# A change to a kernel

A Trainium2 kernel in Tile for eight cores. Each change is traced through the code before it is run; then its result is given, and at the end why.

## The inputs

From the reference program:

~~~python
D_MODEL = 1024
BATCH = 1
SEQ = 1024
DEPTH = 1
RMS_EPS = 1e-6
SSD_D_INNER = 2 * D_MODEL
SSD_HEADDIM = 64
SSD_N_HEADS = SSD_D_INNER // SSD_HEADDIM
SSD_N_GROUPS = 4
SSD_D_STATE = 128
SSD_CONV = 4
SSD_CHUNK = 128
SSD_CONV_DIM = SSD_D_INNER + 2 * SSD_N_GROUPS * SSD_D_STATE
MLSTM_N_HEADS = 4
MLSTM_D_V = 2 * D_MODEL
MLSTM_D_QK = D_MODEL
MLSTM_HEAD_V = MLSTM_D_V // MLSTM_N_HEADS
MLSTM_HEAD_QK = MLSTM_D_QK // MLSTM_N_HEADS
MLSTM_CONV = 4
MLSTM_CHUNK = 128
D_FF = -(-(8 * D_MODEL) // (3 * 256)) * 256
IN_SPLITS = (SSD_D_INNER,
             SSD_CONV_DIM,
             SSD_N_HEADS,
             2 * MLSTM_D_QK,
             MLSTM_D_V,
             MLSTM_D_V,
             2 * MLSTM_N_HEADS,
             2 * D_MODEL)
D_IN_PROJ = sum(IN_SPLITS)
kernel_name = "hybrid_ssd_mlstm_gated_adaln_block"
_first_inputs = setup_float32
_narrow_inputs = setup_float32
~~~

The reference program's inputs, by name, type and shape, before any split over the cores:

~~~text
x: bfloat16 [1, 1024, 1024]
c: bfloat16 [1, 1024]
w_ada: bfloat16 [1, 1024, 6144]
b_ada: bfloat16 [1, 6144]
w_in: bfloat16 [1, 1024, 13352]
ssd_conv_w: bfloat16 [1, 4, 3072]
ssd_conv_b: bfloat16 [1, 3072]
ssd_dt_bias: bfloat16 [1, 32]
ssd_a_log: bfloat16 [1, 32]
ssd_d: bfloat16 [1, 32]
ssd_norm_w: bfloat16 [1, 2048]
mlstm_conv_w: bfloat16 [1, 4, 2048]
mlstm_conv_b: bfloat16 [1, 2048]
mlstm_if_bias: bfloat16 [1, 8]
mlstm_norm_w: bfloat16 [1, 2048]
w_branch_ssd: bfloat16 [1, 2048, 1024]
w_branch_mlstm: bfloat16 [1, 2048, 1024]
w_out: bfloat16 [1, 1024, 1024]
w_ffn_in: bfloat16 [1, 1024, 5632]
w_ffn_out: bfloat16 [1, 2816, 1024]
final_norm_w: bfloat16 [1024]
~~~

## The kernel

This version passes the check below.

~~~python
import math
from contextlib import ExitStack
import concourse.bass as bass
import concourse.tile as tile
from concourse import mybir
from concourse.kernels.custom_comms import mesh
from concourse.replica_groups import get_cc_xor_peer_info
BF = mybir.dt.bfloat16
F32 = mybir.dt.float32
ALU = mybir.AluOpType
AF = mybir.ActivationFunctionType
ALL = [list(range(8))]
EPS = 1e-6
N1, N2, N3, N4 = 3, 10, 12, 12
ARENA = 176 * 1024
dt_bytes = {BF: 2, F32: 4}
LN16 = math.log(16.0)
C_Z, C_XS, C_B, C_C, C_DT = 0, 2048, 4096, 4608, 5120
C_Q, C_K, C_V, C_O, C_IF, C_G = 5152, 6176, 7200, 9248, 11296, 11304
def input_shard_spec():
    return {}
def kernel(tc, ins, outs):
    nc = tc.nc
    V, S, P, T = nc.vector, nc.scalar, nc.gpsimd, nc.tensor
    ds = bass.ds
    es = ExitStack()
    E = mybir.EngineType
    ENG = {E.PE, E.Activation, E.DVE, E.Pool}
    def route(arm, rank):
        info = get_cc_xor_peer_info(arm.logical, (arm.logical % 8) ^ rank, node_id_4=arm.node_id_4)
        return dict(pid=info.peer_pid, routing_id=info.peer_routing_id, dma_engine_mask=info.peer_dma_mask)
    def engines_between(arm, src, dst):
        base = arm.logical - arm.logical % 8
        info = get_cc_xor_peer_info(base + src, src ^ dst, node_id_4=arm.node_id_4)
        return bin(info.peer_dma_mask).count("1")
    es.enter_context(tc.manual_schedule(engines={E.SP}))
    man = tc.manual_schedule(engines=ENG)
    man.__enter__()
    pid = nc.sync.partition_id()
    const = es.enter_context(tc.sbuf_pool(name="const", bufs=1))
    mix2 = es.enter_context(tc.sbuf_pool(name="mix2", bufs=2))
    mix3 = es.enter_context(tc.sbuf_pool(name="mix3", bufs=3))
    arena = es.enter_context(tc.sbuf_pool(name="arena", bufs=1))
    pp = es.enter_context(tc.psum_pool(name="pp", bufs=3))
    ptr = es.enter_context(tc.psum_pool(name="ptr", bufs=2))
    psm = es.enter_context(tc.psum_pool(name="psm", bufs=3))
    held = {}
    def place(size, top=False):
        spans = sorted(held.values())
        edges = [(0, 0)] + spans + [(ARENA, ARENA)]
        holes = [(a[1], b[0]) for a, b in zip(edges, edges[1:]) if b[0] - a[1] >= size]
        if not holes:
            return None
        return holes[-1][1] - size if top else holes[0][0]
    def at(name, shape, dt, top=False):
        n = dt_bytes[dt]
        for d in shape[1:]:
            n *= d
        n = -(-n // 32) * 32
        off = place(n, top)
        assert off is not None, (name, n, sorted((v, k) for k, v in held.items()))
        held[name] = (off, off + n)
        return arena.tile(list(shape), dt, name=name, offset=off)
    def rel(*names):
        for name in names:
            del held[name]
    def mm(shape=(128, 512), dt=F32, name="mm"):
        return pp.tile(list(shape), dt, name="mm", tag="mm")
    def sm(shape=(128, 512), dt=F32):
        return psm.tile(list(shape), dt, name="sm", tag="sm")
    def trp(shape=(128, 8, 128), dt=BF):
        return ptr.tile(list(shape), dt, name="tr", tag="tr")
    w_in = ins["w_in"][0].rearrange("(k p) c -> p k c", p=128)
    w_ada = ins["w_ada"][0].rearrange("(k p) c -> p k c", p=128)
    crow8 = const.tile([8, 128], BF, name="crow8")
    nc.sync.dma_start(out=crow8[:], in_=ins["c"][0].rearrange("(k p) -> k p", p=128))
    wada1 = at("wada1", [128, 8, 256], BF)
    nc.sync.dma_start(out=wada1[:], in_=w_ada[:, :, ds(pid * 256, 256)])
    bada = at("bada", [1, 768], BF)
    nc.sync.dma_start(out=bada[:, 0:256], in_=ins["b_ada"][:, ds(pid * 256, 256)])
    x_sb = at("x_sb", [128, 8, 1024], BF)
    xv = ins["x"][0].rearrange("(c p) d -> p c d", p=128)
    for c in range(0, 8, 2):
        nc.sync.dma_start(out=x_sb[:, c:c + 2, :], in_=xv[:, c:c + 2, :])
    identf = const.tile([128, 128], F32, name="identf")
    P.memset(identf[:], 0.0)
    P.affine_select(out=identf[:], in_=identf[:], pattern=[[-1, 128]], compare_op=ALU.not_equal, fill=1.0, base=0, channel_multiplier=1)
    ident = const.tile([128, 128], BF, name="ident")
    V.tensor_copy(ident[:], identf[:])
    nhalf = const.tile([128, 8], F32, name="nhalf")
    P.memset(nhalf[:], -0.5)
    onesf = const.tile([128, 128], F32, name="onesf")
    P.memset(onesf[:], 1.0)
    ones = const.tile([128, 128], BF, name="ones")
    P.memset(ones[:], 1.0)
    triuf = const.tile([128, 128], F32, name="triuf")
    P.affine_select(out=triuf[:], in_=onesf[:], pattern=[[1, 128]], compare_op=ALU.is_ge, fill=0.0, base=0, channel_multiplier=-1)
    triu = const.tile([128, 128], BF, name="triu")
    V.tensor_copy(triu[:], triuf[:])
    strict = const.tile([128, 128], BF, name="strict")
    P.affine_select(out=strict[:], in_=onesf[:], pattern=[[-1, 128]], compare_op=ALU.is_ge, fill=0.0, base=-1, channel_multiplier=1)
    nl16 = const.tile([128, 1], F32, name="nl16")
    P.memset(nl16[:], -LN16)
    cps = trp((128, 8))
    T.transpose(cps[:], crow8[:], ident[0:8, 0:8])
    cact = const.tile([128, 8], BF, name="cact")
    S.activation(cact[:], cps[:], AF.Silu)
    m1 = sm((1, 256))
    for k in range(8):
        T.matmul(m1[:], lhsT=cact[:, k:k + 1], rhs=wada1[:, k, :], start=k == 0, stop=k == 7)
    mrow1 = at("mrow1", [1, 256], F32)
    V.tensor_add(mrow1[:], m1[:], bada[:, 0:256])
    mall1 = at("mall1", [8, 256], F32)
    mesh.tile_mesh_allgather_device(tc, mall1[:], mrow1[:], "R p f -> S (R p) f", replica_groups=ALL)
    gate = const.tile([1, 4], F32, name="gate")
    nc.sync.dma_start(out=gate[0:1, 0:1], in_=mrow1[0:1, 0:1])
    def load_w(name, segs, n):
        t = at(name, [128, 8, n], BF)
        o = 0
        for off, w in segs:
            nc.sync.dma_start(out=t[:, :, o:o + w], in_=w_in[:, :, ds(off, w)])
            o += w
        return t
    hd = pid // 2
    par = pid % 2
    wv6 = load_w("wv6", [(C_V + pid * 256, 256), (C_DT + pid * 4, 4), (C_IF + 4 + hd, 1), (C_IF + hd, 1)], 262)
    prow = const.tile([1, 16], BF, name="prow")
    nc.sync.dma_start(out=prow[:, 0:4], in_=ins["ssd_dt_bias"][:, ds(pid * 4, 4)])
    nc.sync.dma_start(out=prow[:, 4:5], in_=ins["mlstm_if_bias"][:, ds(4 + hd, 1)])
    nc.sync.dma_start(out=prow[:, 5:6], in_=ins["mlstm_if_bias"][:, ds(hd, 1)])
    nc.sync.dma_start(out=prow[:, 6:10], in_=ins["ssd_a_log"][:, ds(pid * 4, 4)])
    drow = const.tile([1, 4], BF, name="drow")
    nc.sync.dma_start(out=drow[:], in_=ins["ssd_d"][:, ds(pid * 4, 4)])
    wbc = load_w("wbc", [(C_B + par * 512 + hd * 128, 128)], 128)
    cw = at("cw", [5, 5, 128], BF)
    cwf = cw[:].rearrange("t b c -> t (b c)")
    for (wsrc, off, b0, n) in ((ins["mlstm_conv_w"][0], par * 1024 + hd * 256, 0, 256), (ins["ssd_conv_w"][0], pid * 256, 256, 256),
                               (ins["ssd_conv_w"][0], 2048 + par * 512 + hd * 128, 512, 128)):
        nc.sync.dma_start(out=cwf[0:4, b0:b0 + n], in_=wsrc[:, ds(off, n)])
    for (bsrc, off, b0, n) in ((ins["mlstm_conv_b"], par * 1024 + hd * 256, 0, 256), (ins["ssd_conv_b"], pid * 256, 256, 256),
                               (ins["ssd_conv_b"], 2048 + par * 512 + hd * 128, 512, 128)):
        nc.sync.dma_start(out=cwf[4:5, b0:b0 + n], in_=bsrc[:, ds(off, n)])
    wqk = load_w("wqk", [(C_Q + par * 1024 + hd * 256, 256)], 256)
    wxs = load_w("wxs", [(C_XS + pid * 256, 256)], 256)
    wada2 = at("wada2", [128, 8, 512], BF)
    nc.sync.dma_start(out=wada2[:], in_=w_ada[:, :, ds(2048 + pid * 512, 512)])
    nc.sync.dma_start(out=bada[:, 256:768], in_=ins["b_ada"][:, ds(2048 + pid * 512, 512)])
    fnrow = at("fnrow", [1, 1024], BF)
    nc.sync.dma_start(out=fnrow[:], in_=ins["final_norm_w"][:].unsqueeze(0))
    nrow = at("nrow", [32, 128], BF)
    nc.sync.dma_start(out=nrow[0:16, :], in_=ins["ssd_norm_w"][0].rearrange("(k p) -> k p", p=128))
    nc.sync.dma_start(out=nrow[16:32, :], in_=ins["mlstm_norm_w"][0].rearrange("(k p) -> k p", p=128))
    wzo = load_w("wzo", [(C_Z + pid * 256, 256), (C_O + pid * 256, 256)], 512)
    wg = load_w("wg", [(C_G + pid * 256, 256)], 256)
    xown = const.tile([128, 1024], BF, name="xown")
    nc.sync.dma_start(out=xown[:], in_=ins["x"][0, ds(pid * 128, 128), :])
    ssx = const.tile([128, 8], F32, name="ssx")
    rsx = const.tile([128, 8], F32, name="rsx")
    sqa = at("sqa", [128, 1024], BF)
    sqv = at("sqv", [128, 1024], BF)
    dgx = at("dgx", [128, 8, 128], BF)
    def stats(c, on_dve):
        if on_dve:
            V.scalar_tensor_tensor(sqv[:], x_sb[:, c, :], 1.0, x_sb[:, c, :], op0=ALU.mult, op1=ALU.mult, accum_out=ssx[:, c:c + 1])
        else:
            S.activation(sqa[:], x_sb[:, c, :], AF.Square, accum_out=ssx[:, c:c + 1])
    def rstd_x(hf):
        hs = slice(4 * hf, 4 * hf + 4)
        V.tensor_scalar(rsx[:, hs], ssx[:, hs], 1.0 / 1024, EPS, op0=ALU.mult, op1=ALU.add)
        P.tensor_tensor(rsx[:, hs], rsx[:, hs], nhalf[:, 0:4], op=ALU.pow)
    def diag_x(hf):
        for c in range(4 * hf, 4 * hf + 4):
            V.tensor_scalar(dgx[:, c, :], ident[:], rsx[:, c:c + 1], None, op0=ALU.mult)
    hT = [at("hT%d" % hf, [128, 8, 512], BF) for hf in range(2)]
    def x_t(hf, k):
        tp = mm((128, 4, 128)) if k % 2 else trp((128, 4, 128), F32)
        for j in range(4):
            T.matmul(tp[:, j, :], lhsT=x_sb[:, 4 * hf + j, k * 128:(k + 1) * 128], rhs=dgx[:, 4 * hf + j, :], start=True, stop=True)
        return tp[:].rearrange("p c t -> p (c t)")
    def x_evac(hf, k, tpf, on_dve):
        dst = hT[hf][:, k, :]
        if on_dve:
            V.tensor_scalar(dst, tpf, sc1[:, k:k + 1], sh1[:, k:k + 1], op0=ALU.mult, op1=ALU.add)
        else:
            S.activation(dst, tpf, AF.Identity, scale=sc1[:, k:k + 1], bias=sh1[:, k:k + 1])
    for c in range(4):
        stats(c, c % 2 == 1)
    rstd_x(0)
    diag_x(0)
    mps = sm((128, 2, 8))
    for j in range(2):
        T.transpose(mps[:, j, :], mall1[:, j * 128:(j + 1) * 128], identf[0:8, 0:8])
    sh1 = const.tile([128, 8], F32, name="sh1")
    V.tensor_copy(sh1[:].rearrange("p (r j) -> p j r", j=2), mps[:, :, 0:4])
    sc1 = const.tile([128, 8], F32, name="sc1")
    V.tensor_scalar(sc1[:].rearrange("p (r j) -> p j r", j=2), mps[:, :, 4:8], 1.0, None, op0=ALU.add)
    stats(4, False)
    stats(5, True)
    stats(6, False)
    for k in range(8):
        x_evac(0, k, x_t(0, k), k % 2 == 0)
        if k == 1:
            stats(7, False)
            rstd_x(1)
        if k == 4:
            diag_x(1)
    for k in range(8):
        x_evac(1, k, x_t(1, k), k % 2 == 0)
    pbc = sm((128, 16))
    T.matmul(pbc[:, 0:10], lhsT=ones[0:1, :], rhs=prow[:, 0:10], start=True, stop=True)
    par = const.tile([128, 16], F32, name="par")
    V.tensor_copy(par[:, 0:10], pbc[:, 0:10])
    dbc = sm((128, 4))
    T.matmul(dbc[:], lhsT=ones[0:1, :], rhs=drow[:], start=True, stop=True)
    dcol = const.tile([128, 4], F32, name="dcol")
    V.tensor_copy(dcol[:], dbc[:])
    rel("wada1", "x_sb", "mrow1", "mall1", "sqa", "sqv", "dgx")
    wbs = ins["w_branch_ssd"][0].rearrange("(k p) c -> p k c", p=128)
    wbm = ins["w_branch_mlstm"][0].rearrange("(k p) c -> p k c", p=128)
    wou = ins["w_out"][0].rearrange("(k p) c -> p k c", p=128)
    wfi = ins["w_ffn_in"][0].rearrange("(k p) c -> p k c", p=128)
    wfo = ins["w_ffn_out"][0].rearrange("(k p) c -> p k c", p=128)
    plan = [(wbs[:, 4 * i:4 * i + 4, :], 4, 1024) for i in range(4)]
    plan += [(wbm[:, 4 * i:4 * i + 4, :], 4, 1024) for i in range(4)]
    plan += [(wou[:, 4 * i:4 * i + 4, :], 4, 1024) for i in range(2)]
    for j in range(6):
        n = 512 if j < 5 else 256
        plan += [(wfi[:, :, j * 512:j * 512 + n], 8, n), (wfi[:, :, 2816 + j * 512:2816 + j * 512 + n], 8, n)]
    for q in range(6):
        nb = 4 if q < 5 else 2
        plan += [(wfo[:, 4 * q:4 * q + nb, :], nb, 1024)]
    wtiles = []
    done = [0]
    def pump(cap):
        while len(wtiles) < len(plan) and len(wtiles) - done[0] < cap:
            i = len(wtiles)
            src, a, b = plan[i]
            if place(a * b * 2, True) is None:
                return
            t = at("w%d" % i, [128, a, b], BF, True)
            nc.sync.dma_start(out=t[:], in_=src)
            wtiles.append(t)
    def used(n=1, cap=N4):
        for _ in range(n):
            rel("w%d" % done[0])
            done[0] += 1
        pump(cap)
    pump(N1)
    vext = [at("vext%d" % hf, [128, 4, 257], BF) for hf in range(2)]
    for t in vext:
        P.memset(t[:, :, 256:257], 1.0)
    raw6 = at("raw6", [128, 8, 6], F32)
    for c in range(8):
        ps = mm()
        for k in range(8):
            T.matmul(ps[:, 0:262], lhsT=hT[c // 4][:, k, c % 4 * 128:c % 4 * 128 + 128], rhs=wv6[:, k, :], start=k == 0, stop=k == 7)
        S.copy(vext[c // 4][:, c % 4, 0:256], ps[:, 0:256])
        V.tensor_tensor(raw6[:, c, :], ps[:, 256:262], par[:, 0:6], op=ALU.add)
    mine = at("mine", [128, 3, 1024], BF)
    pair = at("pair", [128, 2, 3, 1024], BF)
    xsT = at("xsT", [128, 2, 1024], BF)
    qT = [pair[:, 0, b, :] for b in range(2)]
    kT = [pair[:, 1, b, :] for b in range(2)]
    bT, cT = pair[:, 0, 2, :], pair[:, 1, 2, :]
    blocks = [(wbc, 0, 4, mine[:, 2, :]), (wqk, 0, 0, mine[:, 0, :]), (wqk, 1, 1, mine[:, 1, :]),
              (wxs, 0, 2, xsT[:, 0, :]), (wxs, 1, 3, xsT[:, 1, :])]
    cwc = const.tile([128, 5, 6], F32, name="cwc")
    dgc = at("dgc", [128, 5, 4, 128], BF)
    pres = [at("pre%d" % i, [128, 1028], BF) for i in range(5)]
    for t in pres:
        P.memset(t[:, 0:4], 0.0)
    nwc = const.tile([128, 32], F32, name="nwc")
    diagd = const.tile([128, 2, 128], BF, name="diagd")
    def conv_params():
        cwp = trp((128, 5, 6))
        for b in range(5):
            T.transpose(cwp[:, b, 0:5], cw[:, b, :], ident[0:5, 0:5])
        V.tensor_copy(cwc[:, :, 0:5], cwp[:, :, 0:5])
        for (_, _, ci, _) in blocks:
            P.affine_select(out=dgc[:, ci], in_=cwc[:, ci, 0:4].unsqueeze(2).broadcast_to([128, 4, 128]),
                            pattern=[[0, 4], [1, 128]], compare_op=ALU.is_equal, fill=0.0, base=0, channel_multiplier=-1)
        P.affine_select(out=diagd[:].rearrange("p b (j e) -> p (b j) e", e=64), in_=dcol[:].unsqueeze(2).broadcast_to([128, 4, 64]),
                        pattern=[[0, 2], [64, 2], [1, 64]], compare_op=ALU.is_equal, fill=0.0, base=0, channel_multiplier=-1)
    def proj_block(i):
        wt, bi, ci, dst = blocks[i]
        pre = pres[i]
        for hf in range(2):
            ps = mm()
            for k in range(8):
                T.matmul(ps[:], lhsT=wt[:, k, bi * 128:(bi + 1) * 128], rhs=hT[hf][:, k, :], start=k == 0, stop=k == 7)
            V.tensor_copy(pre[:, 4 + hf * 512:4 + (hf + 1) * 512], ps[:])
    def conv_dve(i):
        wt, bi, ci, dst = blocks[i]
        pre = pres[i]
        acc = at("acc%d" % i, [128, 1024], BF)
        tmp = at("tmp%d" % i, [128, 1024], BF)
        V.tensor_scalar(acc[:], pre[:, 4:1028], cwc[:, ci, 3:4], cwc[:, ci, 4:5], op0=ALU.mult, op1=ALU.add)
        V.tensor_scalar(tmp[:], pre[:, 2:1026], cwc[:, ci, 1:2], None, op0=ALU.mult)
        V.tensor_add(acc[:], acc[:], tmp[:])
        V.scalar_tensor_tensor(acc[:], pre[:, 3:1027], cwc[:, ci, 2:3], acc[:], op0=ALU.mult, op1=ALU.add)
        V.scalar_tensor_tensor(acc[:], pre[:, 1:1025], cwc[:, ci, 0:1], acc[:], op0=ALU.mult, op1=ALU.add)
        S.activation(dst, acc[:], AF.Silu)
    def conv_block(i):
        wt, bi, ci, dst = blocks[i]
        pre = pres[i]
        for hf in range(2):
            ps = trp((128, 512), F32)
            for s in range(4):
                T.matmul(ps[:], lhsT=dgc[:, ci, s, :], rhs=pre[:, 1 + s + hf * 512:513 + s + hf * 512], start=s == 0, stop=s == 3)
            S.activation(dst[:, hf * 512:(hf + 1) * 512], ps[:], AF.Silu, bias=cwc[:, ci, 4:5])
    A = TOT = None
    coef = const.tile([128, 5], F32, name="coef")
    V.memset(coef[:, 4:5], -1.0)
    ab = at("ab", [128, 8, 5], F32)
    sp5 = at("sp5", [128, 8, 5], F32)
    l5 = at("l5", [128, 8, 5], F32)
    cum = at("cum", [128, 2, 8, 5], F32)
    A, TOT = cum[:, 0], cum[:, 1]
    dec = at("dec", [128, 8, 4], F32)
    expA = at("expA", [128, 8, 4], F32)
    expT = at("expT", [128, 8, 4], F32)
    lft = at("lft", [128, 8], F32)
    z8 = at("z8", [128, 8], F32)
    bg = at("bg", [128, 8], F32)
    u = at("u", [128, 8], F32)
    mrow = at("mrow", [1, 1024], F32)
    mc = at("mc", [128, 8], F32)
    mend = at("mend", [128, 9], F32)
    dtm = at("dtm", [128, 8, 128], BF)
    wib = at("wib", [128, 8, 128], BF)
    wst = at("wst", [128, 8], F32)
    spc = at("spc", [128, 8], F32)
    emt = at("emt", [128, 8], F32)
    gma = [at("gma%d" % hf, [128, 4, 4, 128], BF) for hf in range(2)]
    vw = [at("vw%d" % hf, [128, 4, 257], BF) for hf in range(2)]
    V.memset(z8[:], 0.0)
    V.memset(mend[:, 0:1], 0.0)
    def gs1():
        S.activation(coef[:, 0:4], par[:, 6:10], AF.Exp)
        V.tensor_scalar(coef[:, 0:4], coef[:, 0:4], -1.0, None, op0=ALU.mult)
        t5 = raw6[:, :, 0:5]
        V.tensor_scalar(raw6[:, :, 4:5], raw6[:, :, 4:5], -1.0, None, op0=ALU.mult)
        V.scalar_tensor_tensor(ab[:], t5, -1.0, t5, op0=ALU.mult, op1=ALU.max)
        S.activation(ab[:], ab[:], AF.Exp, scale=-1.0)
        S.activation(ab[:], ab[:], AF.Ln, bias=1.0)
        V.scalar_tensor_tensor(sp5[:], t5, 0.0, ab[:], op0=ALU.max, op1=ALU.add)
        V.tensor_tensor(l5[:], sp5[:], coef[:].unsqueeze(1).broadcast_to([128, 8, 5]), op=ALU.mult)
    def gs2():
        cps2 = sm((128, 80))
        l5f = l5[:].rearrange("p c h -> p (c h)")
        T.matmul(cps2[:, 0:40], lhsT=triuf[:], rhs=l5f, start=True, stop=True)
        T.matmul(cps2[:, 40:80], lhsT=onesf[:], rhs=l5f, start=True, stop=True)
        V.tensor_copy(cum[:].rearrange("p a c h -> p (a c h)"), cps2[:])
        V.tensor_copy(lft[:], TOT[:, :, 4])
        V.tensor_tensor_scan(bg[:], lft[:], z8[:], 0.0, op0=ALU.add, op1=ALU.add)
        V.tensor_sub(bg[:], bg[:], lft[:])
        V.tensor_add(bg[:], bg[:], A[:, :, 4])
        V.tensor_sub(u[:], raw6[:, :, 5], bg[:])
        V.tensor_sub(dec[:], TOT[:, :, 0:4], A[:, :, 0:4])
        S.activation(dec[:], dec[:], AF.Exp)
        V.tensor_mul(dec[:], dec[:], sp5[:, :, 0:4])
        S.activation(expA[:], A[:, :, 0:4], AF.Exp)
        S.activation(expT[:], TOT[:, :, 0:4], AF.Exp)
    def gs_dr():
        for c in range(8):
            P.affine_select(out=gma[c // 4][:, c % 4], in_=l5[:, c, 0:4].unsqueeze(2).broadcast_to([128, 4, 128]),
                            pattern=[[0, 4], [1, 128]], compare_op=ALU.is_ge, fill=0.0, base=0, channel_multiplier=-1)
    def gs_dm(cs):
        for c in cs:
            gmf = gma[c // 4][:, c % 4].rearrange("p h l -> p (h l)")
            dm = sm()
            T.matmul(dm[:], lhsT=strict[:], rhs=gmf, start=True, stop=True)
            S.activation(gmf, dm[:], AF.Exp)
    def gs3():
        for hf in range(2):
            up = sm((1, 512))
            for j in range(4):
                T.transpose(up[:, j * 128:(j + 1) * 128], u[:, hf * 4 + j:hf * 4 + j + 1], identf[:])
            V.tensor_tensor_scan(mrow[:, hf * 512:(hf + 1) * 512], up[:], z8[0:1, 0:1].broadcast_to([1, 512]),
                                 0.0 if hf == 0 else mrow[:, 511:512], op0=ALU.max, op1=ALU.max)
    def gs4():
        mcp = sm((128, 8))
        for c in range(8):
            T.matmul(mcp[:, c:c + 1], lhsT=mrow[:, c * 128:(c + 1) * 128], rhs=onesf[0:1, 0:1], start=True, stop=True)
        V.tensor_copy(mc[:], mcp[:])
        for hf in range(2):
            mb = sm((128, 4, 128))
            T.matmul(mb[:].rearrange("p a b -> p (a b)"), lhsT=onesf[0:1, :], rhs=mrow[:, hf * 512:(hf + 1) * 512], start=True, stop=True)
            dtf = at("dtf%d" % hf, [128, 4, 128], F32)
            V.tensor_copy(mend[:, 1 + hf * 4:5 + hf * 4], mb[:, :, 127])
            for j in range(4):
                c = hf * 4 + j
                V.tensor_scalar(dtf[:, j, :], mb[:, j, :], u[:, c:c + 1], 0.0, op0=ALU.subtract, op1=ALU.max)
                S.activation(wib[:, c, :], mb[:, j, :], AF.Exp, scale=-1.0, bias=mend[:, c:c + 1])
            S.activation(dtm[:, hf * 4:hf * 4 + 4, :], dtf[:], AF.Exp, scale=-1.0, bias=nl16[:])
        P.affine_select(out=dtm[:], in_=dtm[:], pattern=[[0, 8], [1, 128]], compare_op=ALU.is_ge, fill=0.0, base=0, channel_multiplier=-1)
        V.tensor_sub(wst[:], u[:], mend[:, 1:9])
        S.activation(wst[:], wst[:], AF.Exp, bias=nl16[:])
        V.tensor_sub(spc[:], mend[:, 0:8], mend[:, 1:9])
        S.activation(spc[:], spc[:], AF.Exp)
        V.tensor_add(emt[:], bg[:], mc[:])
        S.activation(emt[:], emt[:], AF.Exp, scale=-1.0)
        for c in range(7):
            V.tensor_scalar(vw[c // 4][:, c % 4, :], vext[c // 4][:, c % 4, :], wst[:, c:c + 1], None, op0=ALU.mult)
    mall2 = at("mall2", [8, 512], F32)
    sh2 = const.tile([128, 8], F32, name="sh2")
    sc2 = const.tile([128, 8], F32, name="sc2")
    gbc = at("gbc", [128, 3, 1024], BF)
    def mod2a():
        m2 = sm((1, 512))
        for k in range(8):
            T.matmul(m2[:], lhsT=cact[:, k:k + 1], rhs=wada2[:, k, :], start=k == 0, stop=k == 7)
        mrow2 = at("mrow2", [1, 512], F32)
        V.tensor_add(mrow2[:], m2[:], bada[:, 256:768])
        mesh.tile_mesh_allgather_device(tc, mall2[:], mrow2[:], "R p f -> S (R p) f", replica_groups=ALL)
    def mod2b():
        mps2 = sm((128, 4, 8))
        for j in range(4):
            T.transpose(mps2[:, j, :], mall2[:, j * 128:(j + 1) * 128], identf[0:8, 0:8])
        V.tensor_copy(sh2[:].rearrange("p (r j) -> p j r", j=4), mps2[:, :, 2:4])
        V.tensor_scalar(sc2[:].rearrange("p (r j) -> p j r", j=4), mps2[:, :, 4:6], 1.0, None, op0=ALU.add)
        nps = sm((128, 32), BF)
        T.transpose(nps[:], nrow[:], ident[0:32, 0:32])
        V.tensor_copy(nwc[:, 0:16], nps[:, 0:16])
        V.tensor_scalar(nwc[:, 16:32], nps[:, 16:32], 0.5, None, op0=ALU.mult)
        gb = at("gb", [8, 512], BF)
        V.tensor_copy(gb[:], mall2[:])
        for i in range(2):
            for hf in range(2):
                ps = sm()
                r = (0, 6)[i] + hf
                T.matmul(ps[:], lhsT=ident[0:8, r:r + 1].broadcast_to([8, 128]), rhs=gb[:], start=True, stop=True)
                S.activation(gbc[:, i, hf * 512:(hf + 1) * 512], ps[:], AF.Copy, scale=(0.5, 1.0)[i])
        for hf in range(2):
            ps = sm()
            T.matmul(ps[:], lhsT=ones[0:1, :], rhs=fnrow[:, hf * 512:(hf + 1) * 512], start=True, stop=True)
            S.copy(gbc[:, 2, hf * 512:(hf + 1) * 512], ps[:])
    cbm = at("cbm", [128, 8, 128], BF)
    def cb_all():
        for hf in range(2):
            cb = sm((128, 4, 128))
            for j in range(4):
                c = hf * 4 + j
                T.matmul(cb[:, j, :], lhsT=bT[:, c * 128:(c + 1) * 128], rhs=cT[:, c * 128:(c + 1) * 128], start=True, stop=True)
            V.tensor_tensor(cbm[:, hf * 4:hf * 4 + 4, :], cb[:], triu[:].unsqueeze(1).broadcast_to([128, 4, 128]), op=ALU.mult)
    def exchange():
        with tc.collective(replica_groups=ALL, shared_outs=[pair[:]], sems=1, stream="pair") as cc:
            for arm in tc.SwitchCoreId([E.Pool]):
                r = arm.logical % 8
                for to in (r ^ 1, r):
                    cc.remote_dma(pair[:, r % 2], mine[:], remote_sem=cc.sems[0], **route(arm, to))
                n = engines_between(arm, r ^ 1, r) + engines_between(arm, r, r)
                cc.wait_inc(cc.sems[0], n, acquire=[pair[:]])
    gs1()
    gs_dr()
    proj_block(0)
    conv_params()
    gs2()
    proj_block(1)
    gs3()
    gs_dm(range(8))
    gs4()
    proj_block(2)
    proj_block(3)
    conv_block(0)
    conv_block(1)
    conv_block(2)
    rel("dtf0", "dtf1", "mrow")
    conv_dve(3)
    proj_block(4)
    exchange()
    mod2a()
    conv_dve(4)
    man.__exit__(None, None, None)
    cb_all()
    qs = at("qs", [128, 2, 8, 128], BF)
    for b in range(2):
        V.tensor_mul(qs[:, b].rearrange("p c l -> p (c l)"), qT[b], wib[:].rearrange("p c l -> p (c l)"))
    rel("wib", "dgc", "pre0", "pre1", "pre2", "pre3", "pre4", "mine", "wv6", "wbc", "wxs", "wqk", "cw")
    rel("acc3", "tmp3", "acc4", "tmp4", "bada", "wada2", "mrow2")
    ysend = at("ysend", [128, 8, 258], BF)
    gsend = at("gsend", [128, 8, 256], BF)
    msend = at("msend", [128, 8, 258], BF)
    hst = at("hst", [128, 256], F32)
    hstb = at("hstb", [128, 256], BF)
    cst = at("cst", [128, 2, 257], F32)
    cstb = at("cstb", [128, 2, 257], BF)
    st = {}
    print("MAP", sorted((v[0]//1024, (v[1]-v[0])/1024, k) for k, v in held.items() if v[1]-v[0]>900)); pump(N2); print(len(wtiles))
    def stage0(c):
        cs = slice(c * 128, (c + 1) * 128)
        zo = mm()
        for k in range(8):
            T.matmul(zo[:], lhsT=hT[c // 4][:, k, c % 4 * 128:c % 4 * 128 + 128], rhs=wzo[:, k, :], start=k == 0, stop=k == 7)
        zs = mix2.tile([128, 256], BF, name="zs")
        S.activation(zs[:], zo[:, 0:256], AF.Silu)
        to = mix3.tile([128, 256], BF, name="to")
        S.activation(to[:], zo[:, 256:512], AF.Tanh, scale=0.5)
        tp = trp()
        T.transpose(tp[:, 0, :], xsT[:, 0, cs], ident[:])
        T.transpose(tp[:, 1, :], xsT[:, 1, cs], ident[:])
        T.transpose(tp[:, 2, :], bT[:, cs], ident[:])
        T.transpose(tp[:, 3, :], kT[0][:, cs], ident[:])
        T.transpose(tp[:, 4, :], kT[1][:, cs], ident[:])
        bk = mix3.tile([128, 5, 128], BF, name="bk")
        S.copy(bk[:], tp[:, 0:5, :])
        xv = bk[:, 0:2, :].rearrange("p b (h e) -> p (b h) e", e=64)
        xdt = mix2.tile([128, 4, 64], BF, name="xdt")
        P.tensor_tensor(xdt[:], xv, sp5[:, c, 0:4].unsqueeze(2).broadcast_to([128, 4, 64]), op=ALU.mult)
        xd = mix2.tile([128, 4, 64], BF, name="xd")
        P.tensor_tensor(xd[:], xv, dec[:, c, :].unsqueeze(2).broadcast_to([128, 4, 64]), op=ALU.mult)
        gm = mix2.tile([128, 4, 128], BF, name="gm")
        V.tensor_tensor(gm[:], gma[c // 4][:, c % 4], cbm[:, c, :].unsqueeze(1).broadcast_to([128, 4, 128]), op=ALU.mult)
        st[c] = (zs, to, bk, xdt, xd, gm)
    def ssd(c):
        cs = slice(c * 128, (c + 1) * 128)
        zs, to, bk, xdt, xd, gm = st[c]
        yd = sm((128, 512))
        for b in range(2):
            T.matmul(yd[:, b * 128:(b + 1) * 128], lhsT=xsT[:, b, cs], rhs=diagd[:, b, :], start=b == 0, stop=False, skip_group_check=True)
        for h in range(4):
            T.matmul(yd[:, h * 64:(h + 1) * 64], lhsT=gm[:, h, :], rhs=xdt[:, h, :], start=False, stop=h == 3, skip_group_check=True)
        y1 = mix2.tile([128, 256], BF, name="y1")
        if c > 0:
            T.matmul(yd[:, 256:512], lhsT=cT[:, cs], rhs=hstb[:], start=False, stop=True, skip_group_check=True)
        if c < 7:
            sn = sm((128, 256))
            T.matmul(sn[:], lhsT=bk[:, 2, :], rhs=xd[:].rearrange("p h e -> p (h e)"), start=True, stop=True)
            if c == 0:
                V.tensor_copy(hst[:], sn[:])
            else:
                hsc = mix2.tile([128, 256], F32, name="hsc")
                P.tensor_tensor(hsc[:].rearrange("p (h e) -> p h e", e=64), hst[:].rearrange("p (h e) -> p h e", e=64),
                                expT[:, c, :].unsqueeze(2).broadcast_to([128, 4, 64]), op=ALU.mult)
                V.tensor_tensor(hst[:], hsc[:], sn[:], op=ALU.add)
            S.copy(hstb[:], hst[:])
        if c > 0:
            yo = mix2.tile([128, 4, 64], F32, name="yo")
            V.tensor_tensor(yo[:], yd[:, 256:512].rearrange("p (h e) -> p h e", e=64), expA[:, c, :].unsqueeze(2).broadcast_to([128, 4, 64]), op=ALU.mult)
            V.tensor_tensor(y1[:], yd[:, 0:256], yo[:].rearrange("p h e -> p (h e)"), op=ALU.add)
        else:
            V.tensor_copy(y1[:], yd[:, 0:256])
        V.tensor_mul(ysend[:, c, 0:256], y1[:], zs[:])
        sqo = mix2.tile([128, 256], BF, name="sq", tag="sq")
        S.activation(sqo[:], ysend[:, c, 0:256], AF.Square, accum_out=ysend[:, c, 256:258].bitcast(F32))
    def mlstm(c):
        cs = slice(c * 128, (c + 1) * 128)
        zs, to, bk, xdt, xd, gm = st.pop(c)
        stp = sm((128, 128))
        for b in range(2):
            T.matmul(stp[:], lhsT=kT[b][:, cs], rhs=qT[b][:, cs], start=b == 0, stop=b == 1)
        pst = mix2.tile([128, 128], BF, name="pst")
        V.tensor_tensor(pst[:], stp[:], dtm[:, c, :], op=ALU.mult)
        cns = []
        if c < 7:
            for b in range(2):
                cn = sm((128, 257))
                T.matmul(cn[:], lhsT=bk[:, 3 + b, :], rhs=vw[c // 4][:, c % 4, :], start=True, stop=True)
                cns.append(cn)
        nm = mm((128, 257))
        T.matmul(nm[:], lhsT=pst[:], rhs=vext[c // 4][:, c % 4, :], start=True, stop=c == 0)
        if c > 0:
            for b in range(2):
                T.matmul(nm[:], lhsT=qs[:, b, c, :], rhs=cstb[:, b, :], start=False, stop=b == 1)
        for b, cn in enumerate(cns):
            if c == 0:
                V.tensor_copy(cst[:, b, :], cn[:])
            else:
                V.scalar_tensor_tensor(cst[:, b, :], cst[:, b, :], spc[:, c:c + 1], cn[:], op0=ALU.mult, op1=ALU.add)
        if c < 7:
            S.copy(cstb[:], cst[:])
        rd = mix2.tile([128, 1], F32, name="rd")
        V.tensor_scalar(rd[:], nm[:, 256:257], -1.0, emt[:, c:c + 1], op0=ALU.mult, op1=ALU.max)
        V.tensor_scalar(rd[:], nm[:, 256:257], rd[:], None, op0=ALU.max)
        V.reciprocal(rd[:], rd[:])
        hn = mix2.tile([128, 256], BF, name="hn")
        S.activation(hn[:], nm[:, 0:256], AF.Copy, scale=rd[:])
        sqm = mix2.tile([128, 256], BF, name="sq", tag="sq")
        S.activation(sqm[:], hn[:], AF.Square, accum_out=msend[:, c, 256:258].bitcast(F32))
        V.scalar_tensor_tensor(msend[:, c, 0:256], to[:], 1.0, hn[:], op0=ALU.add, op1=ALU.mult)
    def gates(c2):
        ps = mm()
        for j in range(2):
            c = c2 * 2 + j
            for k in range(8):
                T.matmul(ps[:, j * 256:(j + 1) * 256], lhsT=hT[c // 4][:, k, c % 4 * 128:c % 4 * 128 + 128], rhs=wg[:, k, :],
                         start=(k == 0 and j == 0), stop=k == 7, skip_group_check=True)
        S.activation(gsend[:, 2 * c2:2 * c2 + 2, :], ps[:].rearrange("p (a b) -> p a b", a=2), AF.Tanh, scale=0.5)
    I32 = mybir.dt.int32
    yrec = mrec = grec = None
    for i in range(10):
        if i < 8:
            stage0(i)
        if 1 <= i < 9:
            ssd(i - 1)
            if i == 8:
                mesh.tile_mesh_alltoall_device(tc, yrec[:].bitcast(I32), ysend[:].bitcast(I32), replica_groups=ALL)
        if i in (3, 4, 8, 9):
            gates({3: 0, 4: 1, 8: 2, 9: 3}[i])
        if i == 9:
            mod2b()
            mesh.tile_mesh_alltoall_device(tc, grec[:], gsend[:], replica_groups=ALL)
        if i >= 2:
            mlstm(i - 2)
        if i == 5:
            rel("hT0", "gma0", "vext0", "vw0")
            yrec = at("yrec", [128, 8, 258], BF)
            grec = at("grec", [128, 8, 256], BF)
            mrec = at("mrec", [128, 8, 258], BF)
            pump(N3)
    mesh.tile_mesh_alltoall_device(tc, mrec[:].bitcast(I32), msend[:].bitcast(I32), replica_groups=ALL)
    nc.sync.dma_start(out=gate[0:1, 1:2], in_=mrec[0:1, 0, 256:258].bitcast(F32))
    rel("fnrow", "nrow", "mall2", "gb")
    rel("hT1", "wzo", "wg", "gma1", "cbm", "xsT", "ysend", "gsend")
    rel("vext1", "pair", "dtm", "vw1", "qs", "msend", "hst", "hstb", "cst", "cstb")
    pump(N4)
    man = tc.manual_schedule(engines=ENG)
    man.__enter__()
    s1 = at("s1", [128, 1], F32)
    V.tensor_reduce(s1[:], yrec[:, :, 256:258].bitcast(F32).rearrange("p r o -> p (r o)"), axis=mybir.AxisListType.X, op=ALU.add)
    V.tensor_scalar(s1[:], s1[:], 1.0 / 2048, EPS, op0=ALU.mult, op1=ALU.add)
    P.tensor_tensor(s1[:], s1[:], nhalf[:, 0:1], op=ALU.pow)
    yT = at("yT", [128, 16, 128], BF)
    mT = at("mT", [128, 16, 128], BF)
    def to_chan(dst, rec, ncol):
        for q in range(4):
            tp = trp((128, 4, 128))
            for j in range(4):
                b = q * 4 + j
                T.transpose(tp[:, j, :], rec[:, b // 2, (b % 2) * 128:(b % 2) * 128 + 128], ident[:])
            V.tensor_tensor(dst[:, q * 4:q * 4 + 4, :], tp[:], nwc[:, ncol + q * 4:ncol + q * 4 + 4].unsqueeze(2).broadcast_to([128, 4, 128]), op=ALU.mult)
    to_chan(yT, yrec, 0)
    os_ = [mm(), mm()]
    for b in range(16):
        for hf in range(2):
            T.matmul(os_[hf][:], lhsT=yT[:, b, :], rhs=wtiles[b // 4][:, b % 4, hf * 512:(hf + 1) * 512], start=b == 0, stop=b == 15)
        if b % 4 == 3:
            used()
    s4 = at("s4", [128, 4], F32)
    V.tensor_reduce(s4[:], mrec[:, :, 256:258].bitcast(F32).rearrange("p (h r) o -> p h (r o)", r=2), axis=mybir.AxisListType.X, op=ALU.add)
    V.tensor_scalar(s4[:], s4[:], 1.0 / 512, EPS, op0=ALU.mult, op1=ALU.add)
    P.tensor_tensor(s4[:], s4[:], nhalf[:, 0:4], op=ALU.pow)
    for h in range(4):
        V.tensor_scalar(mrec[:, 2 * h:2 * h + 2, 0:256], mrec[:, 2 * h:2 * h + 2, 0:256], s4[:, h:h + 1], None, op0=ALU.mult)
    to_chan(mT, mrec, 16)
    gp = at("gp", [128, 8, 256], BF)
    V.tensor_scalar(gp[:], grec[:], 1.0, None, op0=ALU.add)
    grf = gp[:].rearrange("p r f -> p (r f)")
    mg1 = at("mg1", [128, 1024], BF)
    for hf in range(2):
        hs = slice(hf * 512, (hf + 1) * 512)
        V.scalar_tensor_tensor(mg1[:, hs], os_[hf][:], s1[:], grf[:, hs], op0=ALU.mult, op1=ALU.mult)
    mg2 = at("mg2", [128, 1024], BF)
    mgT = at("mgT", [128, 8, 128], BF)
    om = [mm(), mm()]
    for hf in range(2):
        for b in range(16):
            T.matmul(om[hf][:], lhsT=mT[:, b, :], rhs=wtiles[4 + b // 4][:, b % 4, hf * 512:(hf + 1) * 512], start=b == 0, stop=b == 15)
        hs = slice(hf * 512, (hf + 1) * 512)
        V.tensor_tensor(mg2[:, hs], om[hf][:], grf[:, 1024 + hf * 512:1024 + (hf + 1) * 512], op=ALU.mult)
        V.tensor_add(mg2[:, hs], mg2[:, hs], mg1[:, hs])
    rel('yT', 'mg1')
    used(4)
    x1 = at("x1", [128, 1024], F32)
    ow = [mm(), sm()]
    def mg_t(hf):
        tp = trp((128, 4, 128))
        for j in range(4):
            T.transpose(tp[:, j, :], mg2[:, hf * 512 + j * 128:hf * 512 + (j + 1) * 128], ident[:])
        S.copy(mgT[:, hf * 4:hf * 4 + 4, :], tp[:])
    mg_t(0)
    for hf in range(2):
        for b in range(4):
            T.matmul(ow[hf][:], lhsT=mgT[:, b, :], rhs=wtiles[8][:, b, hf * 512:(hf + 1) * 512], start=b == 0, stop=False)
    used()
    mg_t(1)
    ss2 = at("ss2", [128, 2], F32)
    junk = at("junk", [128, 1024], BF)
    x1b = at("x1b", [128, 1024], BF)
    for hf in range(2):
        hs = slice(hf * 512, (hf + 1) * 512)
        for b in range(4, 8):
            T.matmul(ow[hf][:], lhsT=mgT[:, b, :], rhs=wtiles[9][:, b - 4, hf * 512:(hf + 1) * 512], start=False, stop=b == 7)
        xg = at("xg%d" % hf, [128, 512], F32)
        V.tensor_tensor(xg[:], ow[hf][:], gbc[:, 0, hs], op=ALU.mult)
        V.tensor_add(x1b[:, hs], xg[:], xown[:, hs])
        S.activation(junk[:, hs], x1b[:, hs], AF.Square, accum_out=ss2[:, hf:hf + 1])
        P.tensor_tensor(x1[:, hs], xg[:], xown[:, hs], op=ALU.add)
    used()
    def rstd_of(ss, name):
        r = at(name, [128, 1], F32)
        V.tensor_add(r[:], ss[:, 0:1], ss[:, 1:2])
        V.tensor_scalar(r[:], r[:], 1.0 / 1024, EPS, op0=ALU.mult, op1=ALU.add)
        P.tensor_tensor(r[:], r[:], nhalf[:, 0:1], op=ALU.pow)
        return r
    r2 = rstd_of(ss2, "r2")
    dg2 = at("dg2", [128, 128], BF)
    V.tensor_scalar(dg2[:], ident[:], r2[:], None, op0=ALU.mult)
    og = at("og", [128, 7, 1024], BF)
    P.memset(og[:], 0.0)
    h2T = at("h2T", [128, 8, 128], BF)
    for hf in range(2):
        tp = trp((128, 4, 128), F32)
        for j in range(4):
            k = hf * 4 + j
            T.matmul(tp[:, j, :], lhsT=x1b[:, k * 128:(k + 1) * 128], rhs=dg2[:], start=True, stop=True)
        for j in range(4):
            k = hf * 4 + j
            if j % 2 == 0:
                V.tensor_scalar(h2T[:, k, :], tp[:, j, :], sc2[:, k:k + 1], sh2[:, k:k + 1], op0=ALU.mult, op1=ALU.add)
            else:
                S.activation(h2T[:, k, :], tp[:, j, :], AF.Identity, scale=sc2[:, k:k + 1], bias=sh2[:, k:k + 1])
    act = at("act", [128, 2816], BF)
    actT = at("actT", [128, 22, 128], BF)
    def act_t(j):
        nb = 4 if j < 5 else 2
        tp = trp((128, 4, 128))
        for b in range(nb):
            T.transpose(tp[:, b, :], act[:, j * 512 + b * 128:j * 512 + (b + 1) * 128], ident[:])
        S.copy(actT[:, j * 4:j * 4 + nb, :], tp[:, 0:nb, :])
    for j in range(6):
        n = 512 if j < 5 else 256
        wg_t, wu_t = wtiles[10 + 2 * j], wtiles[11 + 2 * j]
        pg, pu = mm(), sm()
        for k in range(8):
            T.matmul(pg[:, 0:n], lhsT=h2T[:, k, :], rhs=wg_t[:, k, :], start=k == 0, stop=k == 7)
        used()
        for k in range(8):
            T.matmul(pu[:, 0:n], lhsT=h2T[:, k, :], rhs=wu_t[:, k, :], start=k == 0, stop=k == 7)
        used()
        js = slice(j * 512, j * 512 + n)
        tg = mix2.tile([128, 512], BF, name="tgf", tag="tgf")
        S.activation(tg[:, 0:n], pg[:, 0:n], AF.Silu)
        V.tensor_tensor(act[:, js], tg[:, 0:n], pu[:, 0:n], op=ALU.mult)
        if j > 0:
            act_t(j - 1)
    of = [mm(), mm()]
    ss3 = at("ss3", [128, 2], F32)
    for hf in range(2):
        hs = slice(hf * 512, (hf + 1) * 512)
        for i in range(22):
            if hf == 0 and i == 16:
                act_t(5)
            T.matmul(of[hf][:], lhsT=actT[:, i, :], rhs=wtiles[22 + i // 4][:, i % 4, hs], start=i == 0, stop=i == 21)
        x2 = at("x2_%d" % hf, [128, 512], F32)
        V.tensor_tensor(x2[:], of[hf][:], gbc[:, 1, hs], op=ALU.mult)
        V.tensor_add(x1[:, hs], x1[:, hs], x2[:])
        S.activation(junk[:, hs], x1[:, hs], AF.Square, accum_out=ss3[:, hf:hf + 1])
    used(6)
    rel("act", "actT", "h2T", "x1b", "mgT", "mg2", "gp", "mT", "xg0", "xg1")
    r3 = rstd_of(ss3, "r3")
    xo = at("xo", [128, 1024], BF)
    V.scalar_tensor_tensor(xo[:], x1[:], r3[:], gbc[:, 2, :], op0=ALU.mult, op1=ALU.mult)
    with tc.collective(replica_groups=ALL, shared_outs=[og[:]], sems=1) as cc:
        for arm in tc.SwitchCoreId([E.Pool]):
            r = arm.logical % 8
            if r:
                cc.remote_dma(og[:, r - 1, :], xo[:], remote_sem=cc.sems[0], **route(arm, 0))
            else:
                cc.wait_entry_barrier(synchronizes=[])
                cc.wait_inc(cc.sems[0], sum(engines_between(arm, q, 0) for q in range(1, 8)), acquire=[og[:]])
    nc.sync.dma_start(out=outs[0][0, 0:128, :], in_=xo[:])
    nc.sync.dma_start(out=outs[0][0, 128:1024, :].rearrange("(r p) d -> p r d", p=128), in_=og[:])
    man.__exit__(None, None, None)
    es.close()
~~~

## The check

Each version is built for the chip and then run in the instruction-level simulator with its race detector on. The run must end, and the outputs must be finite and agree with the reference within bounds. A version can fail by a data race, a semaphore race, a deadlock, NaN or inf, wrong values, a read of memory that it has not written, or a refusal by the build. The simulator fills memory that was never written with NaN and refuses most reads of bytes that still belong to an earlier tile. Tile gives a tile its slot at its first write; tiles of one tag take their slots in the order in which the code first writes them, while other ready work may be reordered; a deadlock over slots is found when the kernel is built. The race detector takes semaphore waits and drains, with what follows from them, as order. Queue order serves between TensorE's matmuls and transposes, except in the row-tile case below; on another engine it does not order a compute instruction's write after an earlier compute instruction's read, whatever the distance. It also counts as data races, when nothing orders them, two engines on one PSUM bank and 32-partition quadrant, reads included; two matmuls from different row tiles of one tiling mode into one bank and quadrant; and two Pool instructions in which different Q7 cores both read or both write the same 16 partitions, the cores being counted from each operand's start partition. A wait on an engine's compute instruction covers its earlier compute instructions. Most reads of SBUF or PSUM bytes last written under another tensor's name are refused, padding included.

## Change 1, to the kernel above

~~~diff
--- before.py
+++ after.py
@@ -11,7 +11,7 @@
 AF = mybir.ActivationFunctionType
 ALL = [list(range(8))]
 EPS = 1e-6
-N1, N2, N3, N4 = 3, 10, 12, 12
+N1, N2, N3, N4 = 3, 20, 20, 13
 ARENA = 176 * 1024
 dt_bytes = {BF: 2, F32: 4}
 LN16 = math.log(16.0)
@@ -57,10 +57,15 @@
         for d in shape[1:]:
             n *= d
         n = -(-n // 32) * 32
-        off = place(n, top)
+        off = held.pop("=" + name)[0] if "=" + name in held else place(n, top)
         assert off is not None, (name, n, sorted((v, k) for k, v in held.items()))
         held[name] = (off, off + n)
         return arena.tile(list(shape), dt, name=name, offset=off)
+    def reserve(*sizes):
+        for name, n in sizes:
+            n = -(-n // 32) * 32
+            off = place(n)
+            held["=" + name] = (off, off + n)
     def rel(*names):
         for name in names:
             del held[name]
@@ -82,6 +87,13 @@
     xv = ins["x"][0].rearrange("(c p) d -> p c d", p=128)
     for c in range(0, 8, 2):
         nc.sync.dma_start(out=x_sb[:, c:c + 2, :], in_=xv[:, c:c + 2, :])
+    for name, n in (("sqa", 2048), ("sqv", 2048), ("dgx", 2048), ("mrow1", 1024), ("mall1", 1024)):
+        reserve((name, n))
+    reserve(("hT0", 8192), ("gma0", 4096), ("vext0", 2056), ("vw0", 2056), ("hT1", 8192), ("wzo", 8192), ("wg", 4096),
+            ("gma1", 4096), ("vext1", 2056), ("vw1", 2056), ("dtm", 2048), ("pair", 12288), ("xsT", 4096),
+            ("raw6", 192), ("sp5", 160), ("l5", 160), ("cum", 320), ("dec", 128), ("expA", 128), ("expT", 128),
+            ("fnrow", 2048), ("nrow", 256), ("mall2", 2048), ("gb", 1024), ("bg", 32), ("u", 32), ("mc", 32), ("mend", 36),
+            ("wst", 32), ("spc", 32), ("emt", 32), ("lft", 32), ("z8", 32), ("ab", 160))
     identf = const.tile([128, 128], F32, name="identf")
     P.memset(identf[:], 0.0)
     P.affine_select(out=identf[:], in_=identf[:], pattern=[[-1, 128]], compare_op=ALU.not_equal, fill=1.0, base=0, channel_multiplier=1)
@@ -405,7 +417,6 @@
     mall2 = at("mall2", [8, 512], F32)
     sh2 = const.tile([128, 8], F32, name="sh2")
     sc2 = const.tile([128, 8], F32, name="sc2")
-    gbc = at("gbc", [128, 3, 1024], BF)
     def mod2a():
         m2 = sm((1, 512))
         for k in range(8):
@@ -414,6 +425,7 @@
         V.tensor_add(mrow2[:], m2[:], bada[:, 256:768])
         mesh.tile_mesh_allgather_device(tc, mall2[:], mrow2[:], "R p f -> S (R p) f", replica_groups=ALL)
     def mod2b():
+        gbc = at("gbc", [128, 3, 1024], BF)
         mps2 = sm((128, 4, 8))
         for j in range(4):
             T.transpose(mps2[:, j, :], mall2[:, j * 128:(j + 1) * 128], identf[0:8, 0:8])
@@ -435,6 +447,7 @@
             ps = sm()
             T.matmul(ps[:], lhsT=ones[0:1, :], rhs=fnrow[:, hf * 512:(hf + 1) * 512], start=True, stop=True)
             S.copy(gbc[:, 2, hf * 512:(hf + 1) * 512], ps[:])
+        return gbc
     cbm = at("cbm", [128, 8, 128], BF)
     def cb_all():
         for hf in range(2):
@@ -451,6 +464,15 @@
                     cc.remote_dma(pair[:, r % 2], mine[:], remote_sem=cc.sems[0], **route(arm, to))
                 n = engines_between(arm, r ^ 1, r) + engines_between(arm, r, r)
                 cc.wait_inc(cc.sems[0], n, acquire=[pair[:]])
+    def gates(c2):
+        ps = mm()
+        for j in range(2):
+            c = c2 * 2 + j
+            for k in range(8):
+                T.matmul(ps[:, j * 256:(j + 1) * 256], lhsT=hT[c // 4][:, k, c % 4 * 128:c % 4 * 128 + 128], rhs=wg[:, k, :],
+                         start=(k == 0 and j == 0), stop=k == 7, skip_group_check=True)
+        S.activation(gsend[:, 2 * c2:2 * c2 + 2, :], ps[:].rearrange("p (a b) -> p a b", a=2), AF.Tanh, scale=0.5)
+    gsend = at("gsend", [128, 8, 256], BF)
     gs1()
     gs_dr()
     proj_block(0)
@@ -458,26 +480,29 @@
     gs2()
     proj_block(1)
     gs3()
+    gates(0)
     gs_dm(range(8))
+    conv_dve(0)
     gs4()
     proj_block(2)
     proj_block(3)
-    conv_block(0)
     conv_block(1)
     conv_block(2)
     rel("dtf0", "dtf1", "mrow")
     conv_dve(3)
     proj_block(4)
     exchange()
+    conv_block(4)
+    man.__exit__(None, None, None)
     mod2a()
-    conv_dve(4)
-    man.__exit__(None, None, None)
     cb_all()
     qs = at("qs", [128, 2, 8, 128], BF)
-    for b in range(2):
-        V.tensor_mul(qs[:, b].rearrange("p c l -> p (c l)"), qT[b], wib[:].rearrange("p c l -> p (c l)"))
-    rel("wib", "dgc", "pre0", "pre1", "pre2", "pre3", "pre4", "mine", "wv6", "wbc", "wxs", "wqk", "cw")
-    rel("acc3", "tmp3", "acc4", "tmp4", "bada", "wada2", "mrow2")
+    def scale_q():
+        for b in range(2):
+            V.tensor_mul(qs[:, b].rearrange("p c l -> p (c l)"), qT[b], wib[:].rearrange("p c l -> p (c l)"))
+        rel("wib")
+    rel("dgc", "pre0", "pre1", "pre2", "pre3", "pre4", "mine", "wv6", "wbc", "wxs", "wqk", "cw")
+    rel("acc0", "tmp0", "acc3", "tmp3", "bada", "wada2", "mrow2")
     ysend = at("ysend", [128, 8, 258], BF)
     gsend = at("gsend", [128, 8, 256], BF)
     msend = at("msend", [128, 8, 258], BF)
@@ -486,7 +511,7 @@
     cst = at("cst", [128, 2, 257], F32)
     cstb = at("cstb", [128, 2, 257], BF)
     st = {}
-    print("MAP", sorted((v[0]//1024, (v[1]-v[0])/1024, k) for k, v in held.items() if v[1]-v[0]>900)); pump(N2); print(len(wtiles))
+    pump(N2)
     def stage0(c):
         cs = slice(c * 128, (c + 1) * 128)
         zo = mm()
@@ -578,14 +603,6 @@
         sqm = mix2.tile([128, 256], BF, name="sq", tag="sq")
         S.activation(sqm[:], hn[:], AF.Square, accum_out=msend[:, c, 256:258].bitcast(F32))
         V.scalar_tensor_tensor(msend[:, c, 0:256], to[:], 1.0, hn[:], op0=ALU.add, op1=ALU.mult)
-    def gates(c2):
-        ps = mm()
-        for j in range(2):
-            c = c2 * 2 + j
-            for k in range(8):
-                T.matmul(ps[:, j * 256:(j + 1) * 256], lhsT=hT[c // 4][:, k, c % 4 * 128:c % 4 * 128 + 128], rhs=wg[:, k, :],
-                         start=(k == 0 and j == 0), stop=k == 7, skip_group_check=True)
-        S.activation(gsend[:, 2 * c2:2 * c2 + 2, :], ps[:].rearrange("p (a b) -> p a b", a=2), AF.Tanh, scale=0.5)
     I32 = mybir.dt.int32
     yrec = mrec = grec = None
     for i in range(10):
@@ -593,13 +610,12 @@
             stage0(i)
         if 1 <= i < 9:
             ssd(i - 1)
+            if i == 1:
+                scale_q()
             if i == 8:
                 mesh.tile_mesh_alltoall_device(tc, yrec[:].bitcast(I32), ysend[:].bitcast(I32), replica_groups=ALL)
-        if i in (3, 4, 8, 9):
-            gates({3: 0, 4: 1, 8: 2, 9: 3}[i])
-        if i == 9:
-            mod2b()
-            mesh.tile_mesh_alltoall_device(tc, grec[:], gsend[:], replica_groups=ALL)
+        if i in (3, 8):
+            gates({3: 1, 8: 2}[i])
         if i >= 2:
             mlstm(i - 2)
         if i == 5:
@@ -609,9 +625,13 @@
             mrec = at("mrec", [128, 8, 258], BF)
             pump(N3)
     mesh.tile_mesh_alltoall_device(tc, mrec[:].bitcast(I32), msend[:].bitcast(I32), replica_groups=ALL)
+    gates(3)
+    mesh.tile_mesh_alltoall_device(tc, grec[:], gsend[:], replica_groups=ALL)
+    rel("gma1", "xsT", "ysend")
+    gbc = mod2b()
     nc.sync.dma_start(out=gate[0:1, 1:2], in_=mrec[0:1, 0, 256:258].bitcast(F32))
     rel("fnrow", "nrow", "mall2", "gb")
-    rel("hT1", "wzo", "wg", "gma1", "cbm", "xsT", "ysend", "gsend")
+    rel("hT1", "wzo", "wg", "cbm", "gsend")
     rel("vext1", "pair", "dtm", "vw1", "qs", "msend", "hst", "hstb", "cst", "cstb")
     pump(N4)
     man = tc.manual_schedule(engines=ENG)
~~~

### Trace

1. The hunks, in diff order.
   - Constants: `N2, N3, N4` go from 10, 12, 12 to 20, 20, 13. These cap how many weight tiles are live in the arena.
   - `at` and `reserve`: a reserved "=name" gives its offset to the later `at`.
   - Reserve lists: sqa to mall1, then 70,688 bytes of long-lived tiles.
   - `gbc` moves into `mod2b`, which returns it.
   - `gates` moves above `gs1()`, and a line `gsend = at("gsend", [128, 8, 256], BF)` is added there.
   - `gates(0)` and `conv_dve(0)` go between the gs stages. `conv_block(0)` goes. `conv_block(4)` replaces `conv_dve(4)`. `mod2a` moves past the manual section.
   - `scale_q` is called at i == 1 and releases "wib".
   - The loop calls `gates({3: 1, 8: 2}[i])`. `gates(3)`, the grec all-to-all and `mod2b` follow the mrec all-to-all.

2. Does every reservation fit before the first big release? wada1 4096, bada 1536 and x_sb 16384 end at 22016. The first reserves end at 30208 and the long list at 100896. wv6, wbc, cw, wqk, wxs and wada2 end at 124800. ARENA is 180224. Each reserved size, rounded to 32, equals the size its `at` later computes (vext 2056 and mend 36 become 2080 and 64). This closes.

3. Does the arena hold until the chunk loop? After `rel("wada1", "x_sb", ...)`, w0 to w2 take 155648–180224. mine goes to 5632, dgc to 11776, pre0 to 0, pre1 to pre4 to 16896–25216, and mrow to 25216. wib goes to 124800, cbm to 126848, and the new early gsend to 128896–132992. acc0 and tmp0 end at 137088, dtf0 and dtf1 at 141184. acc3 and tmp3 reuse 25216–29312, mrow2 takes 137088, and qs takes 139136–143232. Every request finds a hole.

4. Which name holds gsend after that? The early line binds `gsend` to a tile at 128896. Further down, the old line stays as context of the diff:
   `ysend = at("ysend", [128, 8, 258], BF)`
   `gsend = at("gsend", [128, 8, 256], BF)`
   `msend = at("msend", [128, 8, 258], BF)`
   In this second `at`, "=gsend" is not in `held`, so `place(n, top)` runs while the first entry is still held. ysend takes 0–4128, so the second gsend gets 4128–8224. `held["gsend"]` is overwritten and Python's `gsend` is rebound. These are two tiles.

5. Which tile does each `gates` call write? `gates` reads `gsend` from the enclosing function when it is called. `gates(0)` runs between `gs3()` and `gs_dm(range(8))`, before the rebinding, and writes `gsend[:, 0:2, :]` of the tile at 128896. At i == 3 `gates(1)` writes `[:, 2:4, :]` of the second tile, at i == 8 `gates(2)` writes `[:, 4:6, :]`, and after the loop `gates(3)` writes `[:, 6:8, :]`. No printed line writes `[:, 0:2, :]` of the second tile, and nothing copies the first tile to it.

6. Does anything read that part? `mesh.tile_mesh_alltoall_device(tc, grec[:], gsend[:], replica_groups=ALL)` takes the whole second tile. Rows 0 and 1 are 2 × 256 × 2 = 1024 bytes per partition, at 4128–5152. Those bytes earlier lay inside bada (4096–5632), a `[1, 768]` tile written on partition 0 only. wada1 ended at 4096, x_sb and mine began at 5632, and pre0 ended at 2080. So on partitions 1–127 no printed line has written them, and on partition 0 they still belong to bada. The read fails on every core and every schedule, either as never-written memory or as another tile's bytes. The simulator fills such memory with NaN.

7. Can the build stop earlier for space in the tail, now that the caps are larger? In the loop w3 goes to 147456, w4 to 130944, w5 to 116608, w6 to 108416 and w7 to 22016; no further 8192 hole exists. At i == 5 yrec goes to 17024, grec to 30208, mrec to 34304, w8 to 38464. gbc takes 100896–107040 (6144 fits the 7520 hole). `pump(N4)` puts w9 at 139264 and w10 to w12 down to 69248. w13 to w16 reuse the slots of w0 to w3. After `used(4)`, w17 to w19 go to 131072, 122880 and 114688, and w20 (4096) goes to 110592. x1 takes 32–4128, w21 96320, and junk to xg1 21152–29344. w22 takes 139264. og (14336) takes 48704–63040, h2T 38432, act 40480–46112, actT 63040–68672 inside the hole that ends at 69248. Every `assert off is not None` holds.

8. Does any `rel` name a missing key? acc0, tmp0, acc3 and tmp3 exist, acc4 and tmp4 are no longer named, "wib" is released once in `scale_q`, and "gsend" has one entry. ysend, gma1 and xsT are taken out of the later lists. No KeyError arises.

9. Is `conv_dve(0)` sound where it stands? It needs pre0 from `proj_block(0)` and `cwc` from `conv_params()`, both issued before it. It writes `mine[:, 2, :]`, which `exchange()` sends later. In `conv_block(4)`, block 4 has ci = 3; `conv_params` fills `dgc[:, ci]` for all five blocks, and pre4 comes from `proj_block(4)`. It writes `xsT[:, 1, :]`, first read in `stage0(0)`. These close.

10. Is qs written before `mlstm` uses it? `scale_q()` runs at i == 1. `mlstm(1)`, the first reader since c = 0 skips qs, runs at i == 3. wib is written in `gs4` and released only after `scale_q`. This closes.

11. Do `gates` operands stay legal in the new place? `ps = mm()` is one bank (512 fp32) written by TensorE and read by ScalarE. The Trainium skill's page on PSUM says a `first_mm` matmul clears the bits of the whole 2 KiB bank; `start=(k == 0 and j == 0)` sets it once per bank, so j = 1 overwrites columns whose bits are clear. hT0 and wg are complete by then. This closes.

12. Is gbc available to its readers? `gbc = mod2b()` precedes the reads `gbc[:, 0, hs]`, `gbc[:, 1, hs]` and `gbc[:, 2, :]`. mall2 and nrow are released only after `mod2b`. This closes.

13. Weighing: the one certain fault is that `gates(0)` fills a gsend tile which the kept second `at("gsend", ...)` then replaces, so the grec all-to-all reads two rows that nobody wrote. No schedule avoids it, and space and releases close earlier. Whether the builder refuses a repeated tile name at another offset does not follow from the printed lines. The version is forecast to fail on the read of unwritten gsend bytes.

Verdict before the run: it reads memory that it has not written, or goes out of bounds (chance of passing: 3 in 100).

### Result

The version read memory that it had not written, or went out of bounds.

~~~text
concourse.bass_interp.WorkerFailure: Worker process crashed during simulation: 1 (exit code 1), 2 (exit code 1), 3 (exit code 1), 5 (exit code 1), 6 (exit code 1), 7 (exit code 1)
Worker 1 raised RuntimeError: Attempt to read data for sbuf tensor gsend_2375 (id: 103) accessed memory that's potentially conflicting with
- bada_125 (line 63, id: 8)
(The other workers' errors are in this exception's `raised`, and on stderr.)
~~~

## Trying a fix

Steps 4 to 6 found this: `gsend_2375` is the second `gsend`, whose rows 0 and 1 overlap `bada_125` (id 8). `gates(0)` and the later `gates` calls should share one tile, the one that is sent. Deleting the second `at` shifts the arena, so the fix reserves holes for `og`, `act`, `actT` and `h2T` before `pump(N4)`.

~~~diff
--- before.py
+++ after.py
@@ -505,5 +505,4 @@
     rel("acc0", "tmp0", "acc3", "tmp3", "bada", "wada2", "mrow2")
     ysend = at("ysend", [128, 8, 258], BF)
-    gsend = at("gsend", [128, 8, 256], BF)
     msend = at("msend", [128, 8, 258], BF)
     hst = at("hst", [128, 256], F32)
@@ -634,4 +633,5 @@
     rel("hT1", "wzo", "wg", "cbm", "gsend")
     rel("vext1", "pair", "dtm", "vw1", "qs", "msend", "hst", "hstb", "cst", "cstb")
+    reserve(("og", 14336), ("act", 5632), ("actT", 5632), ("h2T", 2048))
     pump(N4)
     man = tc.manual_schedule(engines=ENG)
~~~

All four `gates` calls fill one tile at 128896–132992. Deletion alone leaves `og` a largest hole of 12352 against 14336. With the reserve, `og` takes 42560–56896, the other three 0–13312; `yT`, `mT` and `gp` reach 69184, `mgT` 124800, `x1` 13376, `xg0` 56896, and w8 to w22 still fit. The main risk is a fault the crash hid, such as a race in the moved collectives. Chance of passing: 77 in 100.

The patched version passed the check.

The run confirms that one `gsend` tile clears the read and that the new layout builds; the patched version was not run on a chip. It cures the fault. No run tested the deletion without the `reserve` line, so the need for that line rests on the count, which is given for `og` alone. By the same count it gives up an early load: w8 finds no hole at `pump(N3)` and waits for `pump(N4)`.

## Why change 1 failed

The rule comes from the check: most reads of bytes never written, or last written under another tensor's name, are refused. Before the change the single `gsend` line stood ahead of every `gates` call, so all four filled the tile that was sent.

A chip would be harmed too, by the code: the first 256 tokens' gates never reach the sent tile, and stale bytes go to grec, `gp` and the output (not run).

The trace in hindsight. The forecast was right, and steps 4 to 6 decided it. One small slip in step 7: "In the loop w3 goes to 147456" places those loads wrongly; `pump(N2)`, which loads w3 to w7, stands before `for i in range(10)`. Its offsets recount correctly. The result settles the doubt left in step 13: a repeated tile name was accepted by the build. The error came in the simulation, after the build had run every `at` and `rel` of the kernel, so step 7's asserts held and step 8's releases raised no KeyError; the offsets themselves stay a paper count. They hold for the two-tile layout only, and the patched version needed a count of its own.

To carry over. When a change moves an allocation earlier so that a writer can run sooner, check that the old allocation line is gone: a second `at` of the same name rebinds it, and the earlier writes stay in a tile that nobody reads. After deleting the line, recount the arena, since every later offset may shift.
